# A change to a kernel

A Trainium2 kernel in raw Bass. Each change is traced through the code before it is run; then its result is given, and at the end why.

## The inputs

From the reference program:

~~~python
D_MODEL = 1024
BATCH = 1
SEQ = 1024
DEPTH = 2
N_MIXERS = 2
N_LRU_LAYERS = (DEPTH + N_MIXERS - 1) // N_MIXERS
N_RWKV_LAYERS = DEPTH // N_MIXERS
D_RNN = 1280
LRU_BLOCKS = 10
LRU_BLOCK = D_RNN // LRU_BLOCKS
CONV_WIDTH = 4
LRU_C = 8.0
LRU_MIN_RAD = 0.9
LRU_MAX_RAD = 0.999
RW_HEAD = 64
RW_HEADS = D_MODEL // RW_HEAD
LORA_DECAY = 64
LORA_AAA = 64
LORA_MV = 32
LORA_GATE = 160
N_SHIFT_MIX = 6
RW_GN_EPS = 64e-5
D_FF = ((8 * D_MODEL // 3 + 255) // 256) * 256
D_PLE = 256
RMS_EPS = 1e-6
_first_inputs = first_inputs
_narrow_inputs = first_inputs
DEPTH_2 = 1
CONV_WIDTH_2 = D_MODEL
CONV_SIZE = 31
SSM_WIDTH = D_MODEL // 2
SSM_GROUP = 16
SSM_GROUPS = SSM_WIDTH // SSM_GROUP
SSM_STATE = 64
DT_MIN = 0.001
DT_MAX = 0.1
LN_EPS = 1e-5
IN_SPLITS = (2 * CONV_WIDTH_2, CONV_WIDTH_2, SSM_WIDTH, SSM_WIDTH, D_MODEL, D_MODEL)
IN_WIDTH = sum(IN_SPLITS)
IN_OFFSETS = [int(v) for v in np.cumsum(IN_SPLITS)[:-1]]
_drawn_inputs = setup_inputs
def setup_inputs(seed=0):
    out = dict(first_inputs(seed))
    for name, value in second_inputs(seed + 1).items():
        if name != "x":
            out[name + "_2"] = value
    return out
def setup_inputs(seed=0):
    import zlib
    import numpy as np
    out = dict(_drawn_inputs(seed))
    spreads = {}
    factors = {'conv_b_2': 5.302,
     'conv_ln_gain_2': 3.648,
     'conv_ln_bias_2': 8.0,
     'ssm_lambda_re_2': 64.0,
     'ssm_lambda_im_2': 40.872,
     'ssm_log_dt_2': 44.208,
     'ssm_b_re_2': 57.296,
     'ssm_b_im_2': 58.672,
     'ssm_c_re_2': 58.928,
     'ssm_c_im_2': 56.64,
     'b_ssm_glu_2': 61.1,
     'post_norm_gain_2': 3.592}
    for name, (base, spread) in spreads.items():
        noise = np.random.default_rng([zlib.crc32(name.encode()), seed]).standard_normal(out[name].shape)
        drawn = base * np.exp(spread * noise) if base else spread * noise
        out[name] = jnp.asarray(drawn.astype(out[name].dtype))
    for name, factor in factors.items():
        out[name] = (out[name] * factor).astype(out[name].dtype)
    return out
~~~

## The kernel

This version passes the check below. Parts that the changes do not touch are left out, as marked.

~~~python
import numpy as np
import concourse.bass as bass
from concourse import mybir
from contextlib import ExitStack
P = 128
T = 1024
HALF = 512
D = 1024
DT = D // P
RNN = 1280
RT = RNN // P
FF = 2816
# ... lines 13 to 48 left out
    def at(self, n):
        return self.base + n
# ... lines 51 to 59 left out
def build(nc, A, out, stop=None, start=None):
    fp32, r32 = mybir.dt.float32, mybir.dt.float32r
# ... lines 62 to 64 left out
    with ctx:
# ... lines 66 to 83 left out
        def weight_ring(place):
# ... lines 85 to 87 left out
            whi[:] = [place(f"whi{n}{s}", [P, KMAX, P], r32) for s in "ABC"]
            wlo[:] = [place(f"wlo{n}{s}", [P, KMAX, P], r32) for s in "ABC"]
# ... lines 90 to 93 left out
            def at(self, name, shape, dt, kib):
                return nc.alloc_sbuf_tensor_at(name, shape, dt, offset=self.base + int(kib * 1024))
# ... lines 96 to 126 left out
        def after(name, n):
            s = sig(name)
            return s.sem, s.at(n)
# ... lines 130 to 1719 left out
                        dve.tensor_tensor(aa, aa, ss, ALU.mult).then_inc(*tick("op_q"))
                        dve.tensor_tensor(by_chunk(rr), by_chunk(rr), pex[:, z, :, 1:1 + CHUNK], ALU.mult).then_inc(*tick("op_q"))
                        dve.tensor_tensor(ab, ab, ss, ALU.mult).then_inc(*tick("op_q"))
                    self.first_lows(dve, range(2, DT))
                    dve.wait_ge(*after("tail_sum", DT - 1))
                    dve.memset(xn[:, :, 0:LEAD1], 0.0)
                    dve.memset(qt[:, 0:LEAD1], 0.0).then_inc(*tick("tm_lead"))
                    self.scaled(dve, 1, True)
                    self.scaled(dve, 1, False)
                    dve.wait_ge(*after("tail_r", 1))
                    dve.wait_ge(*after("tm_lead", 1))
                    for k in range(DT):
                        normed(k)
                    moved(0)
                    join(0)
                    self.scaled(dve, 2, True)
                    hidden_low(0)
                    tables = prepare.on_vector(dve)
                    next(tables)
                    self.scaled(dve, 2, False)
                    moved(1)
                    next(tables)
                    join(1)
                    hidden_low(1)
                    moved(2)
                    mixed(1, "r")
                    join(2)
                    hidden_low(2)
                    next(tables)
                    mixed(2, "v")
                    next(tables)
                    mixed(3, "k")
                    dve.wait_ge(*after("tm_lo", 4 * DT))
                    dve.memset(reset, 1.0).then_inc(*tick("op_consts"))
                    dve.memset(pex[:, :, :, 0:1], 1.0).then_inc(*tick("op_consts"))
                    dve.wait_ge(*after("op_consts", 1))
                    dve.memset(reset[:, 0:T:CHUNK], 0.0).then_inc(*tick("op_consts"))
                    def finish(m):
                        finish_keys(m)
                        finish_rest(m)
                    run_sums(0)
                    before(0)
                    finish_keys(0)
                    run_sums(1)
                    before(1)
                    finish_rest(0)
                    for m in range(2, DT):
                        if m == 2:
                            bonus(0)
                        bonus(m - 1)
                        run_sums(m)
                        if m < DT - 1:
                            before(m)
                            finish(m - 1)
                        else:
                            finish(m - 1)
                            before(m)
                    finish(DT - 1)
                    bonus(DT - 1)
            def passed(self):
                n = len(self.stored)
                passed({f"tm_out_{s}": 16 * ((n - s + 2) // 3) for s in range(3)})
                passed({"tm_x": DT, "tm_hi": 4 * DT, "tm_lo": 4 * DT, "mx_t": 3 * DT, "mx_x": 3 * DT, "x_free": 3 * (DT - 1),
                        "lora_act": 3, "lora_pre": 3, "lora_hi": 3, "lora_lo": 3, "w_scaled": 6, "tm_lead": 1, "op_consts": 3, "mu1": 2,
                        "op_q": 4 * DT, "g_mm": 6, "g_low": 2})
                passed({n: DT for n in ("sa_mm", "op_sq", "op_ab", "op_s", "op_p", "op_pi", "op_pc", "op_k2", "op_rk", "op_n2", "op_rksum",
                                        "op_log", "op_root", "op_kk", "op_b")})
                passed({f"op_{n}_in_{z}": 16 * DT // 2 for n in "rv" for z in range(2)})
                passed({f"op_out_{n}_{z}": 16 * DT // 2 for n in ("rr", "ks", "aa", "ab", "vv") for z in range(2)})
                passed({"op_out_rr_0": 16})
        @stage
        def first_layer():
            PART = (5, 5)
            with ExitStack() as c:
                at, ring_at = Arena("arena0", 186, c).at, {}
                for t, k in zip("ABC", range(3)):
                    ring_at[f"whi0{t}"], ring_at[f"wlo0{t}"] = 4 * k, 12 + 4 * k
                ring_at["wraw0A"], ring_at["wraw0B"] = 24, 28
                weight_ring(lambda name, shape, dt: at(name, shape, dt, ring_at[name]))
                rms = at("flow0_rms", [P, 2, T], fp32, 48)
# ... lines 1800 to 1806 stand in the diff
                sp8 = at("lru_sp", [P, 10, RT], fp32, 118.5)
                xh, xl = at("flow0_xh", [P, DT, T], r32, 120), at("flow0_xl", [P, DT, T], r32, 152)
                fraw = at("fast0_raw", [P, 6, 2, HALF], fp32, 24)
                fe, fs = at("fast0_e", [P, 2, HALF], fp32, 56), at("fast0_s", [P, 2, HALF], fp32, 60)
                fg = at("fast0_g", [P, 2, 2, HALF], fp32, 64)
                places = [72, 88, 104, 120, 152, 136, 168]
                fh = [at(f"fast0_xh{i}", [P, 4, HALF], r32, k) for i, k in enumerate(places)]
                fl = [at(f"fast0_xl{i}", [P, 4, HALF], r32, k + 8) for i, k in enumerate(places)]
                fr = [at(f"fast0_xr{i}", [P, 4, HALF], fp32, k + 8) for i, k in enumerate(places)]
                ftmp = at("fast0_tmp", [P, HALF], fp32, 184)
                zh, zl = at("ple0_xh", [P, DT, T], r32, 72), at("ple0_xl", [P, DT, T], r32, 104)
                gate, up = at("ple0_gate", [P, T], fp32, 64), at("ple0_up", [P, T], fp32, 68)
                p = at("ple0_p", [P, PLE_T, T], fp32, 136)
                ph, pl_ = at("ple0_ph", [P, PLE_T, T], r32, 144), at("ple0_pl", [P, PLE_T, T], r32, 152)
                square = at("tail_square", [P, T], fp32, 160)
                xn = at("tm_xn", [P, DT, LEAD1 + T], fp32, 136)
                mu1 = at("tm_mu1", [P, 6 * DT], fp32, 168.25)
                qt = at("tm_qt", [P, LEAD1 + T], fp32, 168.5)
                mt = at("tm_t", [P, 2, T], fp32, 172.75)
                sq = at("tm_sq", [P, T], fp32, 180.75)
                wah, wal = at("tm_wah", [P, T], r32, 56), at("tm_wal", [P, T], r32, 60)
                gh, gl = at("tm_gh", [P, 2, T], r32, 32), at("tm_gl", [P, 2, T], r32, 40)
                g_first, g_last = over_h("tm_g_first", [P, 4, T], fp32, 0), over_h("tm_g_last", [P, 4, T], fp32, 16)
                gates_kept.extend([g_first[:, j, :] for j in range(4)] + [g_last[:, j, :] for j in GATE_OVER])
                rr, vv = over_h("tm_rr", [P, 2, T], fp32, 16), over_h("tm_vv", [P, 2, T], fp32, 24)
                rr7, vv7 = at("tm_rr7", [P, T], fp32, 56), at("tm_vv7", [P, T], fp32, 60)
                st = at("tm_stage", [P, 2, T], fp32, 64)
                pex = at("op_p", [P, 2, T // CHUNK, 1 + CHUNK], fp32, 136)
                ks, sw, ss, aa = (at(f"op_{n}", [P, 2, T], fp32, 144.25 + 8 * k) for k, n in enumerate(("k", "w", "s", "a")))
                reset = at("op_reset", [P, T], fp32, 176.25)
                rows = [room_a[:, k, :] for k in range(4)] + [room_b[:, k, :] for k in range(2)]
                xf, (ta, ti, av, tz), e = rows[0:2], rows[2:6], rms[:, 1, :]
                gates = (gate_ring[:, 0, :], gate_ring[:, 1, :])
                W = Flow()
                X = Operand(W, 0, "norm_mix0", xh, xl, rms[:, 0, :], rms[:, 1, :])
                Y = FastOperand(W, "norm_ffn0", fh, fl, fr, ftmp[:, :], rms[:, 0, :], rms[:, 1, :])
                Z = Operand(W, 1, "norm_ple0", zh, zl, rms[:, 0, :], up[:, :], gate[:, :], rms[:, 1, :])
                at_rec, at_gate, gate_turns, at_out = [], [], [], []
                for n in range(RT + 1):
                    if n < RT:
                        at_rec.append(W.strip(A["hawk_in"][RT + n, :, :], DT))
                    if n > 0:
                        gate_turns.append((W.extra(), W.extra()))
                    if n < RT:
                        at_gate.append(W.strip(A["hawk_in"][n, :, :], DT))
                    if n == 0:
                        X.plan_norm()
                for j in range(2):
                    first = sum(PART[:j]) * P
                    at_out.append([W.strip(A["hawk_out"][m, :, first:first + PART[j] * P], PART[j]) for m in range(DT)])
                fast = Fast(W, fraw, fe, fs, fh, fl)
                F = FastFeed(W, 0, fast, Y, Z, fr, (p[:, :, :], ph[:, :, :], pl_[:, :, :], gate[:, :], up[:, :], fg))
                tail = SquareSum(W, rms[:, 1, :], square[:, :])
                tail.plan()
                prepare = SsmPrepare(W, over_h, at, 168.5, 48, 184.75)
                room = ScanRoom(at)
                rooms.append(room)
                M = TimeMixIn(W, zh, zl, tail, (rms[:, 0, :], sq[:, :]), (sq[:, :], st[:, 0, :], st[:, 1, :]),
                              (xn, mu1, qt, mt, wah[:, :], wal[:, :], gh, gl),
                              (pex, {"rr": rr, "vv": vv, "ks": ks, "sw": sw, "ss": ss, "aa": aa, "ab": st, "kk": rms}, reset[:, :]), prepare, (rr7, vv7), room)
                W.scaled = M.at_lora
                M.last_read = F.at_gate[-1]
                raw_y = [gates[1] if n == RT - 1 else raw[:, n, :] for n in range(RT)]
                ys = [(y0h[:, :], y0l[:, :])] + [(xh[:, n, :], xl[:, n, :]) for n in range(DT)] + [(y9h[:, :], y9l[:, :])]
                parts = [ys[0:5], ys[5:10]]
                def col(j, n):
                    return sp8[:, j, n:n + 1]
                with nc.Block() as block:
                    @block.sync
                    def _(sp):
                        sp.dma_start(par[:, 0:DT], A["params"][:, 0:DT]).then_inc(*tick("gain_in", 16))
                        W.load(sp, 0)
                        for k in range(DT):
                            sp.dma_start(H[:, k, :], A["xT"][:, k, :]).then_inc(*tick(f"h_in_{k}", 16))
                            if k == 0:
                                W.load(sp, 1)
                            if k == 4:
                                sp.dma_start(const[:, :, :], A["consts"][:, 0:3, :]).then_inc(*tick("const_in", 16))
                                sp.dma_start(par[:, DT:], A["params"][:, DT:]).then_inc(*tick("par_in", 16))
                        for n in range(RT):
# ... lines 1887 to 1892 left out
                        sp.wait_ge(*after("y_done", RT))
# ... lines 1894 to 1897 left out
                    def _(pe):
                        def lru_gates(n):
                            pe.wait_ge(*after(f"gw_in_{n % 2}", 32 * (n // 2 + 1)))
                            pe.wait_ge(*after("conv", 4 * n + 4))
                            for j, t in enumerate(gate_turns[n]):
                                W.enter(pe, t)
                                for h in range(2):
                                    mm = pe.matmul(W.half(t, h), gw[:, n % 2, j, :], xf[n % 2][:, h * HALF:(h + 1) * HALF],
                                                   start=True, stop=True)
                            mm.then_inc(*tick("lru_mm"))
                        def part(j, count):
                            pe.wait_ge(*after("y_lo", count - 1))
                            W.all_but_last(pe, at_out[j][:2], parts[j])
                            pe.wait_ge(*after("y_lo", count))
                            W.last(pe, at_out[j][:2], parts[j])
                            for n in at_out[j][2:]:
                                W.whole(pe, n, parts[j])
                        W.begin(pe, at_rec[0])
                        for k in range(DT):
                            pe.wait_ge(*X.ready(k))
                            W.product(pe, at_rec[0], k, *X.xs[k])
                            if k == 0:
                                W.begin(pe, at_gate[0])
                            W.product(pe, at_gate[0], k, *X.xs[k])
                        pe.wait_ge(*after("const_in", 16))
                        X.tensor_norm(pe)
                        for n in range(1, RT):
                            W.whole(pe, at_rec[n], X.xs)
                            lru_gates(n - 1)
                            W.whole(pe, at_gate[n], X.xs)
                        lru_gates(RT - 1)
                        W.begin(pe, at_out[0][0])
                        W.begin(pe, at_out[0][1])
                        for k in range(PART[0]):
                            pe.wait_ge(*after("y_lo", k + 1))
                            for n in at_out[0][:2]:
                                W.product(pe, n, k, *parts[0][k])
                        for n in at_out[0][2:]:
                            W.whole(pe, n, parts[0])
                        part(1, RT)
                    @block.scalar
                    def _(act):
                        def lru_acts(n):
                            act.wait_ge(*after("lru_mm", n + 1))
                            act.wait_ge(*after("y_done", n))
                            a, b = gate_turns[n]
                            act.activation(ta, W.flat(a), ACT.Tanh, scale=0.5, bias=col(6, n)).then_inc(*W.out(a))
                            act.activation(ti, W.flat(b), ACT.Tanh, scale=0.5, bias=col(7, n)).then_inc(*W.out(b))
                            act.wait_ge(*W.freed(a))
                            act.activation(av, ta, ACT.Exp, scale=col(5, n), bias=col(5, n)).then_inc(*tick("lru_av"))
                            act.activation(tz, ta, ACT.Tanh, scale=col(4, n), bias=col(4, n)).then_inc(*tick("lru_tz"))
                            act.wait_ge(*after("lru_av", n + 1))
                            act.activation(e, av, ACT.Square).then_inc(*tick("lru_e"))
                            act.wait_ge(*after("lru_ee", n + 1))
                            act.activation(e, e, ACT.Sqrt).then_inc(*tick("lru_s"))
                        def y_high(n):
                            act.wait_ge(*after("y_done", n + 1))
                            if n == 1:
                                act.wait_ge(*after("w_mm", at_gate[-1] + 1))
                            act.activation(ys[n][0], raw_y[n], ACT.Copy).then_inc(*tick("y_hi"))
                        def gelu(n):
                            t = W.turn_of[at_gate[n]]
                            act.wait_ge(*W.freed(t))
                            act.activation(gates[n % 2], gates[n % 2], ACT.Gelu_apprx_tanh, bias=pcol("lru_b_in", n))\
                               .then_inc(*tick("gelu"))
                        W.hi(act, 0)
                        act.wait_ge(*after("gain_in", 16))
                        for m in range(DT):
                            act.wait_ge(*after(f"h_in_{m}", 16))
                            X.high(act, m)
                            if m == 0:
                                W.hi(act, 1)
                            X.square(act, m)
                        W.hi(act, 2)
                        act.wait_ge(*after("prep", 3))
                        act.activation(sp8[:, 2, :], sp8[:, 1, :], ACT.Exp, scale=-1.0).then_inc(*tick("prep_exp"))
                        act.wait_ge(*after("prep", 4))
                        act.activation(sp8[:, 1, :], sp8[:, 3, :], ACT.Ln).then_inc(*tick("prep_log"))
                        act.wait_ge(*after("eps", 1))
                        X.scalar_norm(act)
                        gelu(0)
                        W.hi(act, 4)
                        for n in range(1, RT):
# ... lines 1981 to 1991 stand in the diff
                            if m < 5:
                                y_high(5 + m)
                        for m, s in enumerate(at_out[1]):
                            W.hi(act, s + 3)
                            act.wait_ge(*W.freed(W.turn_of[s]))
                            if m < 4:
                                Y.part(act, 0, m)
                                Y.high(act, 0, m)
                                Y.square(act, m)
                                Y.high(act, 2, m)
                            else:
                                j = m - 4
                                Y.part(act, 1, j)
                                Y.part(act, 4, j)
                                Y.high(act, 1, j)
                                Y.high(act, 4, j)
                                Y.square(act, m)
                                Y.high(act, 3, j)
                    @block.gpsimd
# ... lines 2011 to 2018 stand in the diff
                        pl.wait_ge(*after("w_lo", 2))
# ... lines 2020 to 2026 stand in the diff
                            if m < 5:
                                y_low(5 + m)
                        for m, s in enumerate(at_out[1]):
                            W.lo(pl, s + 3)
                            if m < 4:
                                Y.low(pl, 0, m)
                                Y.low(pl, 2, m)
                            else:
                                Y.low(pl, 1, m - 4)
                    @block.vector
                    def _(dve):
                        lam = par[:, COL["lru_lambda"]:COL["lru_lambda"] + RT]
                        b_in = par[:, COL["lru_b_in"] + RT:COL["lru_b_in"] + 2 * RT]
                        def table(name, j=0):
                            return par[:, COL[name] + j * RT:COL[name] + (j + 1) * RT]
                        prep = Chain(dve, sig("prep"))
                        for n, v in enumerate((RMS_EPS, GN_EPS, LN_EPS, 0.0, RMS_EPS * RMS_EPS)):
                            i = dve.memset(eps[:, n:n + 1], v)
                        i.then_inc(*tick("eps"))
                        dve.wait_ge(*after("gain_in", 16))
                        for m in range(DT):
                            dve.wait_ge(*after(f"h_in_{m}", 16))
                            X.low(dve, m)
                            if m == 0:
                                dve.wait_ge(*after("w_lo", 1))
                                W.one_lo(dve, 1)
                            else:
                                X.sum(dve, m)
                        dve.wait_ge(*after("par_in", 16))
                        prep(dve.tensor_scalar(sp8[:, 0, :], lam, -1.0, 0.0, ALU.mult, ALU.max))
                        prep(dve.scalar_tensor_tensor(out=sp8[:, 1, :], in0=sp8[:, 0, :], scalar=2.0, in1=lam,
                                                      op0=ALU.mult, op1=ALU.add))
                        prep(dve.tensor_scalar(sp8[:, 6, :], table("b_gate_a"), 0.5, None, ALU.mult))
                        dve.wait_ge(*after("prep_exp", 1))
                        prep(dve.tensor_scalar(sp8[:, 3, :], sp8[:, 2, :], 1.0, None, ALU.add))
                        prep(dve.tensor_scalar(sp8[:, 4, :], sp8[:, 3, :], -1.0, None, ALU.add))
                        prep(dve.tensor_scalar(sp8[:, 5, :], sp8[:, 4, :], 0.0, None, ALU.is_equal))
                        dve.wait_ge(*after("prep_log", 1))
                        prep(dve.tensor_tensor(sp8[:, 4, :], sp8[:, 4, :], sp8[:, 5, :], ALU.add))
                        prep(dve.tensor_tensor(sp8[:, 1, :], sp8[:, 1, :], sp8[:, 5, :], ALU.add))
                        prep(dve.reciprocal(sp8[:, 4, :], sp8[:, 4, :]))
                        prep(dve.tensor_tensor(sp8[:, 1, :], sp8[:, 1, :], sp8[:, 4, :], ALU.mult))
                        prep(dve.tensor_tensor(sp8[:, 1, :], sp8[:, 1, :], sp8[:, 2, :], ALU.mult))
                        prep(dve.tensor_tensor(sp8[:, 1, :], sp8[:, 1, :], sp8[:, 0, :], ALU.add))
                        prep(dve.tensor_scalar(sp8[:, 4, :], sp8[:, 1, :], 4.0, None, ALU.mult))
                        prep(dve.tensor_scalar(sp8[:, 5, :], sp8[:, 1, :], -4.0, None, ALU.mult))
                        prep(dve.tensor_scalar(sp8[:, 7, :], table("b_gate_x"), 0.5, None, ALU.mult))
                        prep(dve.tensor_tensor(sp8[:, 8, :], table("conv_w", 0), table("conv_w", 1), ALU.add))
                        prep(dve.tensor_tensor(sp8[:, 8, :], sp8[:, 8, :], table("conv_w", 2), ALU.add))
                        prep(dve.tensor_tensor(sp8[:, 8, :], sp8[:, 8, :], table("conv_w", 3), ALU.add))
                        prep(dve.tensor_tensor(sp8[:, 8, :], sp8[:, 8, :], b_in, ALU.mult))
                        prep(dve.tensor_tensor(sp8[:, 8, :], sp8[:, 8, :], table("conv_b"), ALU.add))
                        prep(dve.tensor_scalar(sp8[:, 9, :], b_in, -1.0, None, ALU.mult))
                        chain_n.append(prep.n)
                        def conv(n):
                            if n > 0:
                                dve.wait_ge(*after("conv", 4 * n))
                            dve.tensor_copy(rec[:, 0:3], col(9, n).to_broadcast([P, 3])).then_inc(*tick("rec_lead"))
                            t = W.turn_of[at_rec[n]]
                            X.scaled(dve, rec[:, 3:3 + T], at_rec[n]).then_inc(*W.out(t))
                            dve.wait_ge(*W.freed(t))
                            dve.wait_ge(*after("rec_lead", n + 1))
                            if n >= 2:
                                dve.wait_ge(*after("lru_x", n - 1))
                                dve.wait_ge(*after("lru_mm", n - 1))
                            x = xf[n % 2]
                            dve.tensor_scalar(x, rec[:, 0:T], pcol("conv_w", n), col(8, n), ALU.mult, ALU.add).then_inc(*tick("conv"))
                            for j in range(1, 4):
                                dve.wait_ge(*after("conv", 4 * n + j))
                                dve.scalar_tensor_tensor(out=x, in0=rec[:, j:j + T], scalar=pcol("conv_w", j * RT + n), in1=x,
                                                         op0=ALU.mult, op1=ALU.add).then_inc(*tick("conv"))
                        def recur(n):
                            dve.wait_ge(*after("lru_tz", n + 1))
                            dve.wait_ge(*after("lru_e", n + 1))
                            dve.scalar_tensor_tensor(out=e, in0=e, scalar=1.0, in1=tz, op0=ALU.add, op1=ALU.mult)\
                               .then_inc(*tick("lru_ee"))
                            dve.wait_ge(*W.freed(gate_turns[n][1]))
                            dve.wait_ge(*after("conv", 4 * n + 4))
                            dve.scalar_tensor_tensor(out=ti, in0=ti, scalar=1.0, in1=xf[n % 2], op0=ALU.add, op1=ALU.mult)\
                               .then_inc(*tick("lru_x"))
                            dve.wait_ge(*after("lru_s", n + 1))
                            dve.wait_ge(*after("lru_x", n + 1))
# ... lines 2109 to 2115 left out
                            dve.tensor_tensor(raw_y[n], ta, gates[n % 2], ALU.mult).then_inc(*tick("y_done"))
                        def gate_in(n):
                            if n >= 2:
                                dve.wait_ge(*after("y_done", n - 1))
# ... lines 2120 to 2132 left out
                        for n in range(1, RT):
# ... lines 2134 to 2136 left out
                        recur(RT - 1)
# ... lines 2138 to 2152 left out
                    retire({n: RT for n in ("lru_mm", "lru_av", "lru_tz", "lru_e", "lru_ee", "lru_s", "lru_x", "lru_b", "lru_h", "y_done", "y_hi", "y_lo",
                                            "gelu", "rec_lead")})
                    retire({"par_in": 16, "gain_in": 16, "const_in": 16, "gw_in_0": 16 * RT, "gw_in_1": 16 * RT, "prep": chain_n.pop(), "prep_exp": 1,
                            "prep_log": 1, "eps": 1, "conv": 4 * RT})
# ... lines 2157 to 2565 left out
                        dve.tensor_tensor(grown[:, :, :], eight[place(("S", n))], S[:, a, :, :], ALU.add).then_inc(*out(("S", n)))
# ... lines 2567 to 3057 left out
        def second_layer():
            with ExitStack() as c:
# ... lines 3060 to 3065 left out
                oh, ol = at("ro_oh", [P, DT, T], r32, 48), at("ro_ol", [P, DT, T], r32, 80)
# ... lines 3067 to 3074 left out
                fh = [at(f"fast1_xh{i}", [P, 4, HALF], r32, 16 * i) for i in range(7)]
                fl = [at(f"fast1_xl{i}", [P, 4, HALF], r32, 16 * i + 8) for i in range(7)]
                fr = [at(f"fast1_xr{i}", [P, 4, HALF], fp32, 16 * i + 8) for i in range(7)]
                zh, zl = at("ple1_xh", [P, DT, T], r32, 0), at("ple1_xl", [P, DT, T], r32, 32)
                gate, up = at("ple1_gate", [P, T], fp32, 176), at("ple1_up", [P, T], fp32, 180)
                p = at("ple1_p", [P, PLE_T, T], fp32, 64)
                ph, pl_ = at("ple1_ph", [P, PLE_T, T], r32, 72), at("ple1_pl", [P, PLE_T, T], r32, 80)
# ... lines 3082 to 3116 left out
        def hybrid():
            with ExitStack() as c:
                at = Arena("arena2", 186, c).at
                rs, y = rooms[1], at("ssm_y", [P, SU, T], fp32, 4)
                yh, yl = at("hb_yh", [P, SU, T], r32, 120), at("hb_yl", [P, SU, T], r32, 168)
                zs = at("hb_zs", [P, SU, T], fp32, 72)
                sq, gg = at("hb_sq", [P, 2, T], fp32, 20), at("hb_gg", [P, 2, T], fp32, 28)
                ch, cl = mh, ml = at("hb_ch", [P, DT, T], r32, 36), at("hb_cl", [P, DT, T], r32, 88)
# ... lines 3125 to 3142 left out
                with nc.Block() as block:
# ... lines 3144 to 3222 left out
                    def _(act):
# ... lines 3224 to 3231 left out
                        def y_high(m):
                            act.wait_ge(*after("glu_z", m + 1))
                            act.wait_ge(*after("w_mm", at_glu[-1] + 1))
                            act.activation(yh[:, m, :], y[:, m, :], ACT.Copy).then_inc(*tick("y_hi"))
# ... lines 3236 to 3251 left out
                        for m in range(SU):
                            y_high(m)
# ... lines 3254 to 3279 left out
                    def _(dve):
                        def y_low(z, m):
                            dve.wait_ge(*after("y_hi", SU * z + m + 1))
                            dve.tensor_tensor(yl[:, m, :], y[:, m, :], yh[:, m, :].bitcast(fp32), ALU.subtract).then_inc(*tick("y_lo"))
# ... lines 3284 to 3290 left out
                        for m in range(SU - 1):
                            y_low(0, m)
# ... lines 3293 to 3296 left out
                        y_low(0, SU - 1)
# ... lines 3298 to 3308 left out
                        for m in range(SU):
                            y_low(1, m)
# ... lines 3311 to 3658 left out
~~~

## The check

Each version is built for the chip and then run in the instruction-level simulator with its race detector on. The run must end, and the outputs must be finite and agree with the reference within bounds. A version can fail by a data race, a semaphore race, a deadlock, NaN or inf, wrong values, a read of memory that it has not written, or a refusal by the build. The simulator fills memory that was never written with NaN and refuses most reads of bytes that still belong to an earlier tile.

## Change 1, to the kernel above

~~~diff
--- before.py
+++ after.py
@@ -1800,7 +1800,7 @@
                 room_a, room_b = at("hawk_room_a", [P, 4, T], fp32, 32), at("hawk_room_b", [P, 2, T], fp32, 56)
                 gate_ring = at("hawk_gate", [P, 2, T], fp32, 64)
                 raw = at("hawk_y", [P, RT - 1, T], fp32, 72)
-                y0h, y0l = at("hawk_y0h", [P, T], r32, 108), at("hawk_y0l", [P, T], r32, 64)
+                y0h, y0l = at("hawk_y0h", [P, T], r32, 108), at("hawk_y0l", [P, T], r32, 72)
                 y9h, y9l = at("hawk_y9h", [P, T], r32, 56), at("hawk_y9l", [P, T], r32, 60)
                 rec = at("hawk_rec", [P, 3 + T], fp32, 112)
                 gw = at("lru_gw", [P, 2, 2, P], fp32, 116.25)
@@ -1981,11 +1981,12 @@
                             W.hi(act, at_rec[n] + 3)
                             lru_acts(n - 1)
                             W.hi(act, at_gate[n] + 3)
+                            if n == 2:
+                                y_high(0)
                             if n == RT - 1:
-                                y_high(0)
+                                for k in range(1, 5):
+                                    y_high(k)
                             gelu(n)
-                        for n in range(1, 5):
-                            y_high(n)
                         lru_acts(RT - 1)
                         for m, s in enumerate(at_out[0]):
                             W.hi(act, s + 3)
@@ -2011,8 +2012,6 @@
                     def _(pl):
                         def y_low(n):
                             pl.wait_ge(*after("y_hi", n + 1))
-                            if n == 0:
-                                pl.wait_ge(*after("y_done", RT - 1))
                             pl.tensor_tensor(ys[n][1], raw_y[n], ys[n][0].bitcast(fp32), ALU.subtract).then_inc(*tick("y_lo"))
                         W.lo(pl, 0)
                         W.next_lo = 2
@@ -2020,7 +2019,9 @@
                         W.lo(pl, 4)
                         for n in range(1, RT):
                             W.lo(pl, at_gate[n] + 3)
-                        for n in range(5):
+                            if n == 2:
+                                y_low(0)
+                        for n in range(1, 5):
                             y_low(n)
                         for m, s in enumerate(at_out[0]):
                             W.lo(pl, s + 3)
~~~

### Trace

1. Hunks in order.
   - `y0l` moves from 64 to 72 KiB (`[P, T]` r32, 4 KiB).
   - ACT: `y_high(0)` moves from trip n = 9 to trip n = 2. `y_high(1..4)` move from after the loop into trip 9, ahead of `gelu(9)`. Semaphore `y_hi`.
   - GpSimd: `y_low(0)` loses its wait on `y_done` >= 9.
   - GpSimd: `y_low(0)` moves to trip n = 2, and `y_low(1..4)` stay after the loop. Semaphore `y_lo`.

2. Bytes. `raw` starts at 72 with 9 rows of 4 KiB, so it covers 72 to 108, and `raw[:, 0, :]` is 72 to 76. The new `y0l` lies exactly on that row. `y0h` is 108 to 112, `rec` starts at 112, and `gate_ring` is 64 to 72. At trip 2 `y0h` therefore overlaps no live hawk buffer.

3. Does `y_low(0)` destroy its own input? It runs `tensor_tensor(ys[0][1], raw_y[0], ys[0][0].bitcast(fp32), subtract)`, with out and in0 at the same addresses, shape and step. Each element is read before its own write, with no shift. The Trainium skill gives each Q7 core its own 16 partitions, so no core crosses into another's bytes. All operands are SBUF and 4-byte, which is legal on this engine.

4. Who else reads or writes row 0 of `raw`? `recur(0)` writes it and ticks `y_done` to 1. `y_high(0)` waits `y_done` >= 1, reads it, and ticks `y_hi` to 1. `y_low(0)` waits `y_hi` >= 1, which covers both that write and that read. Later `recur(n)` calls write `raw_y[n]`, rows 1 to 8, then `gates[1]`.

5. What did the removed wait protect? The old `y0l` at 64 was `gates[0]`, last read by `recur(8)`, whose tick makes `y_done` 9. The new place is not in the gate ring, so that hazard went with the address. Did later `y_low` calls lean on it? `y_low(1)` waits `y_hi` >= 2, and `y_high(1)` waited `y_done` >= 2 and `w_mm` >= `at_gate[-1] + 1`. Hence `xl[:, 0, :]` is no longer read by PE when it is written. `y_low(2..4)` follow ACT in the same order.

6. Can trip 2 deadlock? Strips number rec n = 2n, gate n = 2n+1. ACT does `W.hi(7)`, `lru_acts(1)` (which already waits `y_done` >= 1), `W.hi(8)`, then `y_high(0)`, whose wait is already met. GpSimd does `W.lo(8)`, then waits `y_hi` >= 1, the tick just after `W.hi(8)` on ACT. ACT reaches it needing `lru_mm` 2, which PE gives after strip 4, whose low part was issued at `W.lo(pl, 4)`. Nothing on that path needs a GpSimd instruction behind `y_low(0)`. Next, `W.lo(10)` simply follows.

7. Can trip 9 deadlock? `y_high(1)` waits `w_mm` >= 20, strip 19, ahead of `gelu(9)`. Strip 19's high part came at `W.hi(at_rec[8] + 3)`, in trip 8. Its low part is in `W.lo(pl, at_gate[8] + 3)`, up to 20. PE runs `lru_gates(8)` before `W.whole(at_gate[9])`, needing `conv` 36 and PSUM turns emptied by earlier evacuations. `gelu(9)` itself waits for the gate-9 evacuation, which comes after strip 19, so strip 19 cannot depend on it. The helper bodies and DVE loop lines are left out. The weight ring has three slots ("ABC"), so strip 22 shares strip 19's slot and `W.hi(22)` should need the same completion. `y_done` 2 to 5 were passed by `lru_acts(8)`, which waits for 8.

8. Does writing `xh[:, 0..3, :]` in trip 9 hit a reader? The PE reads of X end with strip 19. After it, ahead of the `at_out[0]` strips, only `lru_gates(9)` runs, on `gw` and `xf`. The w_mm wait stands before all four writes. The Trainium skill states matmuls complete in program order, so that count covers strips 0 to 18 also.

9. Is `y0l` overwritten before PE is done? PE reads `parts[0][0]` during all of `at_out[0]`, after `y_lo` >= 1. `fh[0]` covers 72 to 80 and is first written by `Y.high(act, 0, 0)`, in the `at_out[1]` loop after `act.wait_ge(*W.freed(W.turn_of[s]))`. Strip s = `at_out[1][0]` is multiplied after every `at_out[0]` strip, and its result must exist before it is freed. So the overwrite is ordered after the reads.

10. Counts. `y_hi` is ticked in order 0, 1..4, 5..9, and `y_lo` likewise, each to 10. This fits `retire` with RT and the PE waits `k + 1`. In the printed lines of `first_layer`, `y_hi` keeps one incrementing engine, ACT, and `y_lo` keeps one, GpSimd.

11. Weighing: the riskiest access is `y0l` on row 0 of `raw`, closed by `pl.wait_ge(*after("y_hi", n + 1))` before and by the freed wait ahead of `Y.high` afterwards. The early X overwrite is closed by the `w_mm` wait. The forecast is a pass, with small doubt left for the unprinted helper bodies.

Verdict before the run: it passes the check (chance of passing: 92 in 100).

### Result

The version passed the check. It also gave the right result on a Trainium2 chip.

## Why change 1 passed

A near version failed with a data race:

~~~text
RaceCondition: Single-core race (core 0)
WRITE(fast0_raw_239) without proper synchronization with prior op READ(hawk_y0l_231) which is PE instruction #1095, but this WRITE is only synchronized with PE instructions through #1002. The current op is SDMA packets on HWDGE queue of SP (qSPDynamicHW) engines 0,1,2,3,4,5,6,7,8,9,10,11,12,13,14,15 (#55 on engine 0).
Prior Instruction I-1655 :  PE Matmult out=[dt.float32@psA_set:[[1024, 128], [1, 512]]] in=[dt.float32r@hawk_y0l_231_set:[[1024, 128], [1, 512]], dt.float32r@whi0C_221_set:[[1024, 128], [1, 128]]] start_tensor_calc=False stop_tensor_calc=False tile_size=(128, 128) tile_position=(0, 0) 
[cut]
~~~

From that version to this one:

~~~diff
--- before.py
+++ after.py
@@ -1801,5 +1801,5 @@
                 gate_ring = at("hawk_gate", [P, 2, T], fp32, 64)
                 raw = at("hawk_y", [P, RT - 1, T], fp32, 72)
-                y0h, y0l = at("hawk_y0h", [P, T], r32, 108), at("hawk_y0l", [P, T], r32, 32)
+                y0h, y0l = at("hawk_y0h", [P, T], r32, 108), at("hawk_y0l", [P, T], r32, 72)
                 y9h, y9l = at("hawk_y9h", [P, T], r32, 56), at("hawk_y9l", [P, T], r32, 60)
                 rec = at("hawk_rec", [P, 3 + T], fp32, 112)
@@ -1982,9 +1982,10 @@
                             lru_acts(n - 1)
                             W.hi(act, at_gate[n] + 3)
+                            if n == 2:
+                                y_high(0)
                             if n == RT - 1:
-                                y_high(0)
+                                for k in range(1, 5):
+                                    y_high(k)
                             gelu(n)
-                        for n in range(1, 5):
-                            y_high(n)
                         lru_acts(RT - 1)
                         for m, s in enumerate(at_out[0]):
@@ -2012,6 +2013,4 @@
                         def y_low(n):
                             pl.wait_ge(*after("y_hi", n + 1))
-                            if n == 0:
-                                pl.wait_ge(*after("lru_x", RT - 1))
                             pl.tensor_tensor(ys[n][1], raw_y[n], ys[n][0].bitcast(fp32), ALU.subtract).then_inc(*tick("y_lo"))
                         W.lo(pl, 0)
@@ -2021,5 +2020,7 @@
                         for n in range(1, RT):
                             W.lo(pl, at_gate[n] + 3)
-                        for n in range(5):
+                            if n == 2:
+                                y_low(0)
+                        for n in range(1, 5):
                             y_low(n)
                         for m, s in enumerate(at_out[0]):
~~~

The easiest place to break was the far end of `y0l`'s life, where PE reads it as `parts[0][0]` in every strip of `at_out[0]` while FFN buffers begin to take over the arena. At 72 KiB it spans 72 to 76, inside `fast0_xh0` (72 to 80). The printed writer, `Y.high(act, 0, 0)`, stands after `act.wait_ge(*W.freed(W.turn_of[s]))` for the first strip of `at_out[1]`, which PE multiplies after all of `at_out[0]`. At the near end, `y0l` is row 0 of `raw` itself. `pl.wait_ge(*after("y_hi", n + 1))` puts the exact in-place subtraction after ACT's read.

The near version had `y0l` at 32, so 32 to 36. `fast0_raw` is 6 x 2 x 512 x 4 bytes, 24 KiB, and spans 24 to 48. The message names an SP queue DMA writing `fast0_raw` against PE's read of `hawk_y0l`, with the DMA ordered after PE only through #1002 while the read is #1095. The `lru_x` wait in that version guarded the start of `y0l`, not its end. The address line removes that overlap. The deciding rule, that within one Block an address that a compute engine reads and a DMA then overwrites needs a wait, an explicit drain or a barrier covering its last reader, comes from the code's offsets and the message. The DMA's own lines are left out.

The trace in hindsight. The forecast was right. Step 9 decided it, tracing the new bytes to the next owner and its `freed` wait; steps 3 and 4 closed the in-place write. It did not look at `fast0_raw`, which 72 to 76 does not touch. The numbers recount: strip 19 gives `w_mm` 20, `conv` 36 for `lru_gates(8)`, `y_hi` 1 + 4 + 5 = 10. Steps 6 and 7 rested partly on the unprinted `W` helpers and DVE loop, and step 9 on the unprinted bodies of `Y` and on its naming `Y.high` as first writer. The simulator pass settles the deadlock and race doubts there for the checker; the chip run gave the right result.

To carry over. When a buffer in a hand-placed arena is moved, list every later tensor whose byte range covers the new place, DMA prefetch targets included, and find for each a wait, an explicit drain or a barrier that covers the moved buffer's last reader. A wait guarding its first write says nothing about that end.
